# A change to a kernel

A Trainium2 kernel in Tile. Each change is traced through the code before it is run; then its result is given, and at the end why.

## The inputs

From the reference program:

~~~python
D_MODEL = 1024
BATCH = 1
SEQ = 1024
DEPTH = 1
DEC_BATCH = 8
DEC_SEQ = 8
PAST_LEN = 2048
PAGE_SIZE = 128
N_Q_HEADS = 8
N_KV_HEADS = 2
GROUP = N_Q_HEADS // N_KV_HEADS
HEAD_DIM = 64
WINDOW = 128
N_BUCKETS = 32
MAX_DISTANCE = 128
ATTN_WIDTH = N_Q_HEADS * HEAD_DIM
KV_WIDTH = N_KV_HEADS * HEAD_DIM
HG_HEADS = 4
HG_KDIM = 128
HG_VDIM = 128
HG_WIDTH = HG_HEADS * HG_KDIM
HG_VWIDTH = HG_HEADS * HG_VDIM
HG_CHUNK = 64
D_FF = 2816
EPS = 1e-6
F_TINY = 1e-30
SPLIT_SIZES = (ATTN_WIDTH, KV_WIDTH, KV_WIDTH, HG_WIDTH, HG_WIDTH, HG_VWIDTH, HG_VWIDTH, D_MODEL, D_MODEL)
IN_WIDTH = sum(SPLIT_SIZES)
kernel_name = "hybrid_swa_sink_hgrn2_macaron_step"
_first_inputs = setup_inputs
~~~

The reference program's inputs, by name, type and shape:

~~~text
x_prompt: float32 [1, 1024, 1024]
x_sample: float32 [8, 8, 1024]
cache_win_k: float32 [1, 8, 128, 2, 64]
cache_win_v: float32 [1, 8, 128, 2, 64]
state_hgrn: float32 [1, 8, 4, 128, 128]
ffn1_norm: float32 [1, 1024]
ffn1_w1: float32 [1, 1024, 2816]
ffn1_w3: float32 [1, 1024, 2816]
ffn1_w2: float32 [1, 2816, 1024]
mix_norm: float32 [1, 1024]
w_in: float32 [1, 1024, 4864]
q_norm: float32 [1, 64]
k_norm: float32 [1, 64]
sinks: float32 [1, 8]
rel_bias_table: float32 [32, 8]
hgrn_lb_logits: float32 [2, 512]
hg_norm: float32 [1, 128]
w_up_attn: float32 [1, 512, 1024]
w_up_hgrn: float32 [1, 512, 1024]
w_out: float32 [1, 1024, 1024]
ffn2_norm: float32 [1, 1024]
ffn2_w1: float32 [1, 1024, 2816]
ffn2_w3: float32 [1, 1024, 2816]
ffn2_w2: float32 [1, 2816, 1024]
~~~

## The kernel

This version passes the check below. Parts that the changes do not touch are left out, as marked.

~~~python
from contextlib import ExitStack
import concourse.bass as bass
import concourse.tile as tile
from concourse import mybir
from concourse.masks import make_identity
F32 = mybir.dt.float32
F32R = mybir.dt.float32r
AF = mybir.ActivationFunctionType
ALU = mybir.AluOpType
AX = mybir.AxisListType
P = 128
D = 1024
KC = D // P
NP = 1024
NS = 64
NT = NP + NS
DFF = 2816
NF = DFF // P
EPS = 1e-6
HQ = 8
HD = 64
HH = 4
SCALE = HD ** -0.5
NEG = -3.0e38
F_TINY = 1e-30
SB = 6
GATES_A = range(13)
FA, FB, FH = 3.8, 3.8, 3.8
TK = 2
NS_, NL = 0.8, 1.2
U8 = mybir.dt.uint8
RANGES = ((0, 384), (384, 384), (768, 320))
class Layer:
    def __init__(self, tc, ctx, io):
        self.tc, self.nc, self.io = tc, tc.nc, io
        nc = self.nc
        self.cp = ctx.enter_context(tc.tile_pool(name="cp", bufs=1))
        self.pg = ctx.enter_context(tc.tile_pool(name="pg", bufs=1))
        self.ps = ctx.enter_context(tc.tile_pool(name="ps", bufs=8, space=bass.MemoryType.PSUM))
        self.n = 0
        self.clk = 0.0
        self.debt = 0.0
        self.later = []
        self.todo = []
        self.weng = nc.gpsimd
        self.pre = None
        cp = self.cp
        self.ident = cp.tile([P, P], F32, name="ident")
        make_identity(nc, self.ident)
        self.ones = cp.tile([P, P], F32, name="ones")
        nc.vector.memset(self.ones, 1.0)
    def t(self, tag, shape, dt=F32, bufs=None, name=None):
        self.n += 1
        return self.pg.tile(shape, dt, tag=tag, bufs=bufs, name=f"{name or tag}_{self.n}")
    def psum(self, shape=(P, 512)):
        self.n += 1
        return self.ps.tile(list(shape), F32, tag="ps", name=f"ps_{self.n}")
    def page(self, tag, dt=F32):
        bufs = {"h": 8, "p": 6}[tag]
        return self.t(tag, [P, NT], dt, bufs)
    def u_tiles(self, r):
        n = RANGES[r][1]
        return tuple(self.t(f"u{r}", [P, KC, n], F32R, 2) for _ in range(2))
    def us(self, r):
        self.force(("n", r))
        return [(self.u[r][0][:, k, :], self.u[r][1][:, k, :]) for k in range(KC)]
    def split(self, hi, lo, src, eng=None):
        nc = self.nc
        nc.scalar.copy(out=hi, in_=src)
        (eng or nc.vector).tensor_tensor(out=lo, in0=src, in1=hi.bitcast(F32), op=ALU.subtract)
    def weight(self, src, tag, nb):
        nc = self.nc
        shape = [P] + list(src.shape[1:])
        raw = self.t("raw", shape, F32, 2)
        nc.sync.dma_start(out=raw, in_=src)
        hi = self.t(tag, shape, F32R, nb, name=tag + "h")
        lo = self.t(tag, shape, F32R, nb, name=tag + "l")
        self.split(hi, lo, raw, self.weng)
        return hi, lo
    def defer(self, us, fn, key=None):
        self.later.append((self.clk + us, self.n, fn, key))
        self.n += 1
    def tick(self):
        while self.later:
            d = min(self.later, key=lambda x: x[:2])
            if d[0] > self.clk:
                return
            self.later.remove(d)
            d[2]()
    def force(self, key=None):
        while True:
            ds = [x for x in self.later if key is None or x[3] == key]
            if not ds:
                return
            d = min(ds, key=lambda x: x[:2])
            self.later.remove(d)
            d[2]()
    def fill(self, us):
        self.debt += us
        while self.todo and self.debt > 1.9:
            start = self.clk
            self.todo.pop(0)()
            self.debt -= self.clk - start
    def need(self, unit):
        while unit in self.todo:
            self.todo.pop(0)()
    def mm3(self, out, pairs):
        nc = self.nc
        n = len(pairs)
        for i, ((wh, wl), (uh, ul)) in enumerate(pairs):
            nc.tensor.matmul(out, lhsT=wh, rhs=uh, start=(i == 0), stop=False)
            nc.tensor.matmul(out, lhsT=wh, rhs=ul, start=False, stop=False)
            nc.tensor.matmul(out, lhsT=wl, rhs=uh, start=False, stop=(i == n - 1))
            self.clk += 3 * out.shape[-1] / 2400
            if i % TK == TK - 1 or i == n - 1:
                self.tick()
    def rstd(self, ss, shape, inv_n, tag):
        nc = self.nc
        if shape[1] > 64:
            v, r = (self.t("s", [P, 384], F32, SB, name=tag + x)[:shape[0], :shape[1]] for x in "vr")
        else:
            v, r = (self.t(tag + x, [P, shape[1]], F32, 2)[:shape[0]] for x in "vr")
        nc.vector.tensor_scalar(out=v, in0=ss, scalar1=inv_n, scalar2=EPS, op0=ALU.mult, op1=ALU.add)
        nc.scalar.activation(out=r, in_=v, func=AF.Sqrt)
        nc.vector.reciprocal(out=r, in_=r)
        nc.vector.tensor_tensor(out=v, in0=v, in1=r, op=ALU.mult)
        nc.vector.tensor_tensor(out=v, in0=v, in1=r, op=ALU.mult)
        nc.vector.tensor_scalar(out=v, in0=v, scalar1=-0.5, scalar2=1.5, op0=ALU.mult, op1=ALU.add)
        nc.vector.tensor_tensor(out=r, in0=r, in1=v, op=ALU.mult)
        return r
    def load_x(self, weights):
        nc, io = self.nc, self.io
        self.u = [self.u_tiles(r) for r in range(3)]
        self.xp = io["x_prompt"].rearrange("a t d -> (a t) d")
        self.xs = io["x_sample"].rearrange("b t d -> (b t) d")
        grow = self.t("p", [1, D], F32, 6, name="grow")
        nc.scalar.dma_start(out=grow, in_=io["ffn1_norm"])
        gb = self.t("p", [P, D], F32, 6, name="gb")
        for j in range(2):
            pg = self.psum()
            nc.tensor.matmul(pg, lhsT=self.ones[0:1, :], rhs=grow[:, j * 512:(j + 1) * 512], start=True, stop=True)
            nc.vector.tensor_copy(out=gb[:, j * 512:(j + 1) * 512], in_=pg)
        self.h = [self.page("h") for _ in range(KC)]
        warm = self.t("ss", [P, 3], F32, 3)
        nc.scalar.activation(out=warm, in_=self.ones[:, 0:3], func=AF.Sqrt)
        due = iter((2.0, 2.0, 6.0, 10.0, 10.0, 14.0))
        for r in range(3):
            ss = self.t("ss", [P, 3], F32, 3)
            if r == 2:
                nc.vector.memset(ss, 1.0)
            xs = []
            for j in range(3):
                i = r * 3 + j
                m = P if i < 8 else NS
                x = self.t("wb", [P, D], F32, 6, name="x")
                nc.sync.dma_start(out=x[:m], in_=self.xp[i * P:(i + 1) * P, :] if i < 8 else self.xs)
                jk = self.t("p", [P, D], F32, 6, name="jk")
                nc.scalar.activation(out=jk[:m], in_=x[:m], func=AF.Square, accum_out=ss[:m, j:j + 1])
                (nc.gpsimd if r or j == 1 else nc.vector).tensor_tensor(out=jk[:m], in0=x[:m], in1=gb[:m], op=ALU.mult)
                xs.append((jk, m, x))
            rr = self.rstd(ss, [P, 3], 1.0 / D, "x")
            if r == 0:
# ... lines 163 to 171 left out
    def load_part(self, r, j, x, m, rr):
# ... lines 173 to 176 left out
        for half in range(2):
            pu = self.psum((P, 4, P))
            for c in range(4):
                k = half * 4 + c
                nc.tensor.transpose(pu[:, c, :m], x[:m, k * P:(k + 1) * P], self.ident[:m, :m])
            ks = slice(half * 4, half * 4 + 4)
            (nc.vector.tensor_copy if half else nc.scalar.copy)(out=uh[:, ks, c0:c0 + m], in_=pu[:, :, :m])
            nc.vector.tensor_tensor(out=ul[:, ks, c0:c0 + m], in0=pu[:, :, :m], in1=uh[:, ks, c0:c0 + m].bitcast(F32), op=ALU.subtract)
    def load_h(self):
        nc = self.nc
        def load(i):
            m = P if i < 8 else NS
            x = self.t("wb", [P, D], F32, 6, name="x")
            nc.sync.dma_start(out=x[:m], in_=self.xp[i * P:(i + 1) * P, :] if i < 8 else self.xs)
            for half in range(2):
                self.defer(6.0 + 2 * half, lambda half=half: self.h_part(i, x, half), "h")
        for i in range(3, 9):
            self.defer(4.0 * i, lambda i=i: load(i), "h")
    def h_part(self, i, x, half):
        nc = self.nc
        m = P if i < 8 else NS
        ph = self.psum((P, 4, P))
        for c in range(4):
            k = half * 4 + c
            nc.tensor.transpose(ph[:, c, :m], x[:m, k * P:(k + 1) * P], self.ident[:m, :m])
        for c in range(4):
            k = half * 4 + c
            (nc.scalar.copy if c % 2 else nc.vector.tensor_copy)(out=self.h[k][:, i * P:i * P + m], in_=ph[:, c, :m])
    def norm_square(self, g, r, k, fresh=False):
# ... lines 206 to 214 left out
        def sums():
            for b, o in enumerate(offs):
                nc.tensor.matmul(pss[:, b:b + 1], lhsT=sq[:, o:o + P], rhs=self.ones[:, 0:1], start=(k == 0 and b == 0), stop=(k == KC - 1), skip_group_check=True)
        def root():
            rr = self.rstd(pss[:, :3], [P, 3], 1.0 / D, "n")
            dg = self.t("s", [P, 384], F32, SB, name="dg")
            for b, o in enumerate(offs):
                nc.vector.tensor_scalar(out=dg[:, b * P:(b + 1) * P], in0=self.ident, scalar1=rr[:, b:b + 1], scalar2=None, op0=ALU.mult)
            self.defer(4.5, lambda: apply(dg), key)
        def apply(dg):
            pr = self.psum()
            for b, o in enumerate(offs):
                nc.tensor.matmul(pr[:, o:o + P], lhsT=self.ones, rhs=dg[:, b * P:(b + 1) * P], start=True, stop=True, skip_group_check=True)
            rb = self.t("s", [P, 384], F32, SB, name="rb")[:, :n]
            nc.scalar.copy(out=rb, in_=pr[:, :n])
# ... lines 230 to 232 left out
            def high(k):
                w = self.t("s", [P, 384], F32, SB, name="w")[:, :n]
                (nc.vector if k % 3 == 0 else nc.gpsimd).tensor_tensor(out=w, in0=self.h[k][:, r0:r0 + n], in1=rb, op=ALU.mult)
                nc.scalar.activation(out=uh[:, k, :], in_=w, func=AF.Copy, scale=g[:, k:k + 1])
                self.defer(NL, lambda: low(k, w), key)
            def low(k, w):
                nc.vector.scalar_tensor_tensor(out=ul[:, k, :], in0=w, scalar=g[:, k:k + 1], in1=uh[:, k, :].bitcast(F32), op0=ALU.mult, op1=ALU.subtract)
# ... lines 240 to 244 left out
    def w13(self, w1, w3, f):
        return [self.weight(w.rearrange("a (k p) f -> p (a k) f", p=P)[:, :, f * P:(f + 1) * P], "wa", 6) for w in (w1, w3)]
    def ffn(self, w1, w3, w2_, after_chunk=None, after_first=None):
        nc = self.nc
        def stage_a(f):
# ... lines 250 to 252 left out
            for r, (r0, n) in enumerate(RANGES):
                sl = slice(r0, r0 + n)
                pa, pb = self.psum(), self.psum()
                us = self.us(r)
# ... lines 257 to 264 left out
    def two_stage(self, nf, stage_a, w2, scale, after_chunk, after_first=None):
        nc = self.nc
        w2 = w2.rearrange("a (k p) d -> p (a k) d", p=P)
        G = 2
        def stage_b(fs, ps, last):
            self.force("h")
            w = [self.weight(w2[:, f, :].rearrange("p (k d) -> p k d", k=KC), "wb", 6) for f in fs]
            for r, (r0, n) in enumerate(RANGES):
                sl = slice(r0, r0 + n)
                for k in range(KC):
                    po = self.psum()
                    self.mm3(po[:, :n], [((w[i][0][:, k], w[i][1][:, k]), (ps[i][0][:, sl], ps[i][1][:, sl])) for i in range(len(fs))])
                    nc.vector.scalar_tensor_tensor(out=self.h[k][:, sl], in0=po[:, :n], scalar=scale, in1=self.h[k][:, sl], op0=ALU.mult, op1=ALU.add)
                    if last:
                        after_chunk(r, k)
        pend = []
        for f in range(nf):
            pend.append((f, stage_a(f)))
            if f == 0 and after_first:
                after_first()
            if len(pend) == G + 1:
                stage_b([x[0] for x in pend[:G]], [x[1] for x in pend[:G]], False)
                pend = pend[G:]
        while pend:
            now, pend = pend[:G], pend[G:]
            stage_b([x[0] for x in now], [x[1] for x in now], not pend)
# ... lines 291 to 295 left out
        def part(half):
            for j, c0 in enumerate(range(r0, r0 + n, P)):
                m = min(P, r0 + n - c0)
                y = self.t("p", [P, 512], F32, 6, name="y")
                pt = self.psum((P, 4, P))
                for c in range(4):
                    nc.tensor.transpose(pt[:m, c, :], self.h[half * 4 + c][:, c0:c0 + m], self.ident)
                (nc.scalar.copy if (j + half) % 2 else nc.vector.tensor_copy)(out=y[:m], in_=pt[:m].rearrange("p a b -> p (a b)"))
                nc.sync.dma_start(out=(yp[c0:c0 + m, :] if c0 < NP else ys)[:, half * 512:(half + 1) * 512], in_=y[:m])
        if k % 4 == 3:
            self.defer(1.5, lambda: part(k // 4))
    def column(self, name, n):
        c = self.cp.tile([P, n], F32, name="c_" + name)
        with self.nc.allow_non_contiguous_dma(reason="gains"):
            self.nc.scalar.dma_start(out=c, in_=self.io[name].rearrange("a (k p) -> p (a k)", p=P))
        return c
    def make_bias_rows(self):
        nc, io = self.nc, self.io
        tb = self.cp.tile([32, HQ], F32, name="tb")
# ... lines 315 to 323 left out
        for h in range(HQ):
            pr = self.psum()
            nc.tensor.matmul(pr[:, :384], lhsT=lt[:, h, :], rhs=oh, start=True, stop=True)
            r = self.t("s", [P, 384], F32, SB)
            nc.any.tensor_copy(out=r, in_=pr[:, :384])
            nc.sync.dma_start(out=rv[:, h, :], in_=r)
    def small_consts(self):
        nc, io, cp = self.nc, self.io, self.cp
        self.sink_b = cp.tile([P, HQ], F32, name="sink_b")
        nc.scalar.dma_start(out=self.sink_b, in_=io["sinks"].to_broadcast([P, HQ]))
        self.kn_b = cp.tile([P, HD], F32, name="kn_b")
        nc.scalar.dma_start(out=self.kn_b, in_=io["k_norm"].to_broadcast([P, HD]))
        self.qn = cp.tile([P, 1], F32, name="qn")
        self.hg = cp.tile([P, 1], F32, name="hg")
        with nc.allow_non_contiguous_dma(reason="gains"):
            for j in range(2):
                nc.scalar.dma_start(out=self.qn[j * HD:(j + 1) * HD, :], in_=io["q_norm"].rearrange("a d -> d a"))
            nc.scalar.dma_start(out=self.hg, in_=io["hg_norm"].rearrange("a d -> d a"))
        self.bones2 = cp.tile([P, 2], F32, name="bones2")
        nc.scalar.dma_start(out=self.bones2, in_=io["c_bones2"])
        self.sink_s = cp.tile([P, 2], F32, name="sink_s")
# ... lines 345 to 351 left out
        lg = cp.tile([P, 2, HH], F32, name="lg")
# ... lines 353 to 355 left out
        self.lb = cp.tile([P, HH], F32, name="lb")
        self.omlb = cp.tile([P, HH], F32, name="omlb")
        mx = cp.tile([P, HH], F32, name="lbmx")
# ... lines 359 to 366 left out
    def proj_units(self, load, evac):
        w = []
        def unit(r):
            if not w:
                w.extend(load())
            r0, n = RANGES[r]
            pa = self.psum()
            self.mm3(pa[:, :n], [((w[0][:, k], w[1][:, k]), u) for k, u in enumerate(self.us(r))])
            evac(pa[:, :n], r0, n)
        return [lambda r=r: unit(r) for r in range(3)]
    def w_in(self, c0):
        return self.weight(self.win[:, :, c0:c0 + P], "wa", 6)
    def proj_tok_units(self, c0, evac):
        ws = []
        def unit(i):
            if not ws:
                ws.extend(self.weight(self.win[:, 4 * j:4 * j + 4, c0:c0 + 256], "wa", 6) for j in range(2))
            m = P if i < 8 else NS
            sl = slice(i % 3 * P, i % 3 * P + m)
            pa = self.psum()
            self.mm3(pa[:m, :256], [((u[0][:, sl], u[1][:, sl]), (ws[k // 4][0][:, k % 4], ws[k // 4][1][:, k % 4])) for k, u in enumerate(self.us(i // 3))])
            evac(i, pa[:m, :256], m)
        return [lambda i=i: unit(i) for i in range(9)]
    def keys_values(self):
        nc, io = self.nc, self.io
        self.kT = self.page("h")
        self.v = self.t("wb", [P, 8, P], F32, 6, name="v")
        kna = self.t("wb", [P, 8, P], F32, 6, name="kna")
        def evac(i, pa, m):
            ss = self.t("kss", [P, 2], F32, 2)
            for kv in range(2):
                jk = self.t("s", [P, 384], F32, SB, name="jk")
                nc.scalar.activation(out=jk[:m, :HD], in_=pa[:, kv * HD:(kv + 1) * HD], func=AF.Square, accum_out=ss[:m, kv:kv + 1])
            r = self.rstd(ss[:m], [m, 2], 1.0 / HD, "k")
            kn = kna[:, i, :] if i < 8 else self.t("s", [P, 384], F32, SB, name="kn")
            for kv in range(2):
                nc.vector.scalar_tensor_tensor(out=kn[:m, kv * HD:(kv + 1) * HD], in0=pa[:, kv * HD:(kv + 1) * HD], scalar=r[:, kv:kv + 1], in1=self.kn_b[:m], op0=ALU.mult, op1=ALU.mult)
            vt = self.v[:, i, :] if i < 8 else self.v_s
            nc.scalar.copy(out=vt, in_=pa[:, P:2 * P])
# ... lines 406 to 411 left out
            def back():
                pt = self.psum()
                nc.tensor.transpose(pt[:, :m], kn[:m, :P], self.ident[:m, :m])
                nc.scalar.copy(out=self.kT[:, i * P:i * P + m], in_=pt[:, :m])
            self.defer(6.0, back, "k")
        for unit in self.proj_tok_units(512, evac):
            unit()
        for name in ("k", "v"):
            nc.scalar.dma_start(
# ... lines 421 to 423 left out
    def queries(self):
# ... lines 425 to 427 left out
        for c in range(4):
            def load(c=c):
                raw = self.t("raw", [P, KC, 2, HD], F32, 2)
                for j in range(2):
                    nc.sync.dma_start(out=raw[:, :, j, :], in_=self.win[:, :, j * 256 + c * HD:j * 256 + (c + 1) * HD])
                hi = self.t("wa", [P, KC, P], F32R, 6, name="wah")
                lo = self.t("wa", [P, KC, P], F32R, 6, name="wal")
                self.split(hi, lo, raw.rearrange("p k a b -> p k (a b)"))
                return hi, lo
            def evac(pa, r0, n, c=c):
                sq = self.t("s", [P, 384], F32, SB, name="sqq")
                nc.scalar.activation(out=sq[:, :n], in_=pa, func=AF.Square)
                nc.vector.tensor_scalar(out=self.q[c][:, r0:r0 + n], in0=pa, scalar1=self.qn, scalar2=None, op0=ALU.mult)
                nb = n // P
                def sums():
                    pss = self.psum()
                    for b in range(nb):
                        nc.tensor.matmul(pss[:, 2 * b:2 * b + 2], lhsT=sq[:, b * P:(b + 1) * P], rhs=self.bones2, start=True, stop=True)
                    nc.vector.tensor_copy(out=ssq[:, r0 // P:r0 // P + nb, :, c], in_=pss[:, :2 * nb].rearrange("p (b k) -> p b k", k=2))
                    if n % P:
                        pb = self.psum()
                        nc.tensor.matmul(pb[:, :NS], lhsT=self.bones128, rhs=sq[:, nb * P:n], start=True, stop=True)
                        nc.vector.tensor_copy(out=sss[:, c, :], in_=pb[:, :NS])
                self.defer(2.0, sums, "q")
            for unit in self.proj_units(load, evac):
                unit()
        self.fill(3.0)
        self.force("q")
        self.force("k")
        self.rs = self.rstd(ssq.rearrange("p b k c -> p (b k c)"), [P, 64], 1.0 / HD, "q")
        nc.vector.tensor_scalar(out=self.rs, in0=self.rs, scalar1=SCALE, scalar2=None, op0=ALU.mult)
        rss = self.rstd(sss.rearrange("p c n -> p (c n)"), [P, 4 * NS], 1.0 / HD, "s")
        for c in range(4):
            nc.vector.scalar_tensor_tensor(
                out=self.qs[:, :, c, :], in0=self.q[c][:, NP:].rearrange("p (b t) -> p b t", t=8), scalar=SCALE,
                in1=rss[:, c * NS:(c + 1) * NS].rearrange("p (b t) -> p b t", t=8), op0=ALU.mult, op1=ALU.mult)
    def softmax(self, st, sink, g, tag):
        nc = self.nc
        mx = self.t(tag + "mx", [P, g], F32, 6)
        nm = self.t(tag + "nm", [P, g], F32, 6)
        es = self.t(tag + "es", [P, g], F32, 6)
        den = self.t(tag + "dn", [P, g], F32, 6)
        nc.vector.tensor_reduce(out=mx, in_=st, axis=AX.X, op=ALU.max)
        nc.vector.tensor_tensor(out=mx, in0=mx, in1=sink, op=ALU.max)
        nc.vector.tensor_scalar(out=nm, in0=mx, scalar1=-1.0, scalar2=None, op0=ALU.mult)
        nc.vector.tensor_tensor(out=es, in0=sink, in1=mx, op=ALU.subtract)
        nc.scalar.activation(out=es, in_=es, func=AF.Exp)
        for c in range(g):
            nc.scalar.activation(out=st[:, c, :], in_=st[:, c, :], func=AF.Exp, bias=nm[:, c:c + 1], accum_out=den[:, c:c + 1])
        nc.vector.tensor_tensor(out=den, in0=den, in1=es, op=ALU.add)
        nc.vector.reciprocal(out=den, in_=den)
        return den
    def scores(self, blk):
        nc = self.nc
        w = 256 if blk else P
        k0 = (blk - 1) * P if blk else 0
        q0 = blk * P
        sts = []
        for kv in range(2):
            hs = slice(kv * HD, (kv + 1) * HD)
            st = self.t("p", [P, 4, w], F32, 6, name="st")
            for cp in range(2):
                pq = self.psum((P, 2, 256))
                for i in range(2):
                    c = 2 * cp + i
                    nc.tensor.matmul(pq[:, i, :w], lhsT=self.q[c][hs, q0:q0 + P], rhs=self.kT[hs, k0:k0 + w], start=True, stop=True)
                for i in range(2):
                    c = 2 * cp + i
                    h = kv * 4 + c
                    nc.vector.scalar_tensor_tensor(
                        out=st[:, c, :], in0=pq[:, i, :w], scalar=self.rs[:, blk * 8 + h:blk * 8 + h + 1],
                        in1=self.bias[h // 4][:, h % 4, 256 - w:], op0=ALU.mult, op1=ALU.add)
            sts.append((st, self.softmax(st, self.sink_b[:, kv * 4:kv * 4 + 4], 4, "a")))
            self.fill(FA)
        return sts
    def attend(self, blk, sts):
        nc = self.nc
        nj = 2 if blk else 1
        k0 = blk - 1 if blk else 0
        q0 = blk * P
        pts = []
        for kv in range(2):
            pT = self.t("p", [P, nj, 4, P], F32, 6, name="pT")
            for j in range(nj):
                pp = self.psum((P, 4, P))
                for c in range(4):
                    nc.tensor.transpose(pp[:, c, :], sts[kv][0][:, c, j * P:(j + 1) * P], self.ident)
                (nc.scalar.copy if j else nc.vector.tensor_copy)(out=pT[:, j], in_=pp)
            pts.append(pT)
            self.fill(FB)
        o = self.t("o", [P, 4, 2, HD], F32, 1)
        for kv in range(2):
            hs = slice(kv * HD, (kv + 1) * HD)
            po = self.psum((P, 4, HD + HD))
            for c in range(4):
                for j in range(nj):
                    nc.tensor.matmul(po[:, c, :HD], lhsT=pts[kv][:, j, c, :], rhs=self.v[:, k0 + j, hs], start=(j == 0), stop=(j == nj - 1))
            nc.vector.tensor_tensor(out=o[:, :, kv, :], in0=po[:, :, :HD], in1=sts[kv][1].unsqueeze(2).to_broadcast([P, 4, HD]), op=ALU.mult)
        def back():
            pt = self.psum((P, 4, P))
            for c in range(4):
                nc.tensor.transpose(pt[:, c, :], o[:, c].rearrange("p k d -> p (k d)"), self.ident)
            for c in range(4):
                nc.scalar.copy(out=self.q[c][:, q0:q0 + P], in_=pt[:, c, :])
        self.defer(2.0, back, "o")
        self.fill(FB)
    def attend_sample(self):
        nc, io = self.nc, self.io
        e4 = self.t("p", [8, 4, P], F32, 6, name="e4")
        nc.scalar.dma_start(out=e4, in_=io["c_e4"])
        kc = self.t("wb", [P, 8, P], F32, 6, name="kc")
        vc = self.t("wb", [P, 8, P], F32, 6, name="vc")
        nc.scalar.dma_start(out=kc, in_=io["cache_win_k"].rearrange("a b j k d -> j (a b) (k d)"))
        nc.scalar.dma_start(out=vc, in_=io["cache_win_v"].rearrange("a b j k d -> j (a b) (k d)"))
        kcT = self.t("wb", [P, 8, P], F32, 6, name="kcT")
        for g in range(2):
            pp = self.psum((P, 4, P))
            for b in range(4):
                nc.tensor.transpose(pp[:, b, :], kc[:, g * 4 + b, :], self.ident)
            nc.scalar.copy(out=kcT[:, g * 4:g * 4 + 4, :], in_=pp)
        pb = self.psum((P, 2, 256))
        for kv in range(2):
            for c in range(4):
                nc.tensor.matmul(pb[:, kv, :136], lhsT=e4[:, c, :], rhs=self.bias[kv][0:8, c, 0:136], start=(c == 0), stop=(c == 3))
        bc = self.t("p", [P, 2, P], F32, 6, name="bc")
        bn = self.t("p", [P, 2, 2, NS], F32, 6, name="bn")
        nc.scalar.copy(out=bc, in_=pb[:, :, :P])
        nc.vector.memset(bn, NEG)
        for b in range(8):
            hf, rows = b // 4, slice((b % 4) * 32, (b % 4) * 32 + 32)
            nc.vector.tensor_copy(out=bn[rows, hf, :, b * 8:b * 8 + 8], in_=pb[rows, :, P:P + 8])
        po = self.psum((P, 2, 2, HD))
        rden = {}
        for kv in range(2):
            hs = slice(kv * HD, (kv + 1) * HD)
            pq = self.psum((P, 2, 256))
            for hf in range(2):
                for b in range(4):
                    nc.tensor.matmul(pq[b * 32:(b + 1) * 32, hf, :P], lhsT=self.qs[hs, hf * 4 + b].rearrange("p c t -> p (c t)"),
                                     rhs=kcT[hs, hf * 4 + b, :], start=True, stop=True)
                nc.tensor.matmul(pq[:, hf, P:P + NS], lhsT=self.qs[hs, hf * 4:hf * 4 + 4].rearrange("p b c t -> p (b c t)"),
                                 rhs=self.kT[hs, NP:NT], start=True, stop=True)
            st = self.t("p", [P, 2, P + NS], F32, 6, name="sst")
            for hf in range(2):
                nc.vector.tensor_tensor(out=st[:, hf, :P], in0=pq[:, hf, :P], in1=bc[:, kv, :], op=ALU.add)
                nc.vector.tensor_tensor(out=st[:, hf, P:], in0=pq[:, hf, P:P + NS], in1=bn[:, hf, kv, :], op=ALU.add)
            rden[kv] = self.softmax(st, self.sink_s[:, kv:kv + 1].to_broadcast([P, 2]), 2, "b")
            self.fill(6.0)
            pT = self.t("p", [P, 2, 2, P], F32, 6, name="spT")
            pp = self.psum((P, 2, 2, P))
            for hf in range(2):
                nc.tensor.transpose(pp[:, hf, 0, :], st[:, hf, :P], self.ident)
                nc.tensor.transpose(pp[:NS, hf, 1, :], st[:, hf, P:], self.ident)
                nc.scalar.copy(out=pT[:, hf, 0, :], in_=pp[:, hf, 0, :])
                nc.scalar.copy(out=pT[:NS, hf, 1, :], in_=pp[:NS, hf, 1, :])
            self.fill(3.0)
            for hf in range(2):
                nc.tensor.matmul(po[:, hf, kv, :], lhsT=pT[:NS, hf, 1, :], rhs=self.v_s[:, hs], start=True, stop=False, skip_group_check=True)
                for b in range(4):
                    nc.tensor.matmul(po[b * 32:(b + 1) * 32, hf, kv, :], lhsT=pT[:, hf, 0, b * 32:(b + 1) * 32],
                                     rhs=vc[:, hf * 4 + b, hs], start=False, stop=(b == 3), skip_group_check=True)
        o = self.t("o", [P, 4, 2, HD], F32, 1)
        for kv in range(2):
            nc.vector.tensor_tensor(out=o[:, :2, kv, :], in0=po[:, :, kv, :], in1=rden[kv].unsqueeze(2).to_broadcast([P, 2, HD]), op=ALU.mult)
        self.fill(2.0)
        pt = self.psum((P, 2, P))
# ... lines 594 to 598 left out
    def attention(self):
# ... lines 600 to 608 left out
        prev = None
        for blk in range(8):
            sts = self.scores(blk)
            if prev is not None:
                self.attend(blk - 1, prev)
            prev = sts
        self.attend(7, prev)
        self.force("o")
# ... lines 617 to 619 left out
    def hgrn_values(self, pair):
        nc = self.nc
        vs, vp = [], []
        def evac(i, pa, m):
            if not vs:
                vs.extend(self.t("wb", [P, 8, P], F32, 6, name="hv") for _ in range(2))
                vp.extend(self.t("hvs", [P, P], F32, 4) for _ in range(2))
            if i < 8:
                for j in range(2):
                    nc.any.tensor_copy(out=vs[j][:, i, :], in_=pa[:, j * P:(j + 1) * P])
            else:
                t = self.t("s", [P, 384], F32, SB, name="hvt")
                nc.any.tensor_copy(out=t[:m, :256], in_=pa)
                pp = self.psum()
                nc.tensor.matmul(pp[:, :256], lhsT=self.epad, rhs=t[:m, :256], start=True, stop=True)
                for j in range(2):
                    nc.any.tensor_copy(out=vp[j], in_=pp[:, j * P:(j + 1) * P])
        return (vs, vp), self.proj_tok_units(1792 + pair * 256, evac)
    def hgrn_proj(self, h):
        nc = self.nc
        tiles = []
        def alloc():
            tiles.extend(self.hgrn_tiles())
        def evac_q(pa, r0, n):
            if not tiles:
                alloc()
            qf, ke, f, qx, qff, kef, ff = tiles
            e = min(n, NP - 1 - r0)
            nc.scalar.activation(out=qff[:, r0 + 1:r0 + 1 + e], in_=pa[:, :e], func=AF.Silu)
            if r0 + n > NP:
                nc.scalar.activation(out=qx[:, 2, 15:16], in_=pa[:, e:e + 1], func=AF.Silu)
                nc.scalar.activation(out=qf[:, 8, :].rearrange("p (b t) -> p b t", t=16)[:, :, 1:9],
                                     in_=pa[:, e + 1:].rearrange("p (b t) -> p b t", t=8), func=AF.Silu)
        def evac_f(pa, r0, n):
            qf, ke, f, qx, qff, kef, ff = tiles
            e = min(n, NP - r0)
            sg = self.t("s", [P, 384], F32, SB, name="sg")
            nc.scalar.activation(out=sg[:, :n], in_=pa, func=AF.Sigmoid)
            nc.vector.tensor_scalar(out=sg[:, :n], in0=sg[:, :n], scalar1=self.omlb[:, h:h + 1], scalar2=self.lb[:, h:h + 1], op0=ALU.mult, op1=ALU.add)
            parts = [(kef[:, r0:r0 + e], ff[:, r0:r0 + e], sg[:, :e])]
            if e < n:
                sv = [x[:, 8, :].rearrange("p (b t) -> p b t", t=16)[:, :, 0:8] for x in (ke, f)]
                parts.append((sv[0], sv[1], sg[:, e:n].rearrange("p (b t) -> p b t", t=8)))
            for ko, fo, s in parts:
                nc.vector.tensor_scalar(out=ko, in0=s, scalar1=-1.0, scalar2=1.0, op0=ALU.mult, op1=ALU.add)
                nc.vector.tensor_scalar(out=fo, in0=s, scalar1=F_TINY, scalar2=None, op0=ALU.max)
        units = self.proj_units(lambda: self.w_in(768 + h * P), evac_q) + self.proj_units(lambda: self.w_in(1280 + h * P), evac_f)
        return tiles, units
    def hgrn_tiles(self):
        nc = self.nc
# ... lines 670 to 672 left out
        qx = self.t("qx", [P, 3, P], F32, 1)
# ... lines 674 to 682 left out
    def hgrn_head(self, h, tiles, v, vp):
        nc, io = self.nc, self.io
        qf, ke, f, qx, qff, kef, ff = tiles
        at = self.attT[h % 2]
        for lv in range(7):
# ... lines 688 to 692 left out
            for c in range(8):
                nc.tensor.matmul(pl[:, c], lhsT=ke[:, c, :], rhs=qv[:, c, :, 1, :], start=True, stop=True)
            av = at.rearrange("p c (b two m) -> p c b two m", two=2, m=m)
            mk = self.lmask[:, lv, :].rearrange("p (b m) -> p b m", m=m)
            nc.vector.copy_predicated(out=av[:, :8, :, 1, :].rearrange("p c b m -> p (c b) m"),
                                      mask=self.lmask8(lv, m, nb), data=pl.rearrange("p c b m -> p (c b) m"))
            if nch == 9:
                p9 = self.psum((P, nb, m)) if nb * m == 512 else self.psum()[:, :64].rearrange("p (b m) -> p b m", m=m)
                nc.tensor.matmul(p9, lhsT=ke[:, 8, :], rhs=qv[:, 8, :, 1, :], start=True, stop=True)
                nc.vector.copy_predicated(out=av[:, 8, :, 1, :], mask=mk, data=p9)
            q3 = qff[:, :nch * P].rearrange("p (b two m) -> p b two m", two=2, m=m)
# ... lines 704 to 709 left out
            nc.vector.tensor_tensor(out=tl, in0=tl, in1=tu, op=ALU.mult)
            self.fill(FH)
        s = self.t("wb", [P, 8, P], F32, 6, name="st8")
        kt = self.t("h", [P, 9, P], F32, 8, name="kt")
        for g in range(3):
# ... lines 715 to 718 left out
            nc.any.tensor_copy(out=kt[:, cs[0]:cs[-1] + 1, :], in_=pp[:, :len(cs), :])
        self.fill(FH)
        for g in range(2):
            pu = self.psum((P, 4, P))
            for c in range(4):
                nc.tensor.matmul(pu[:, c, :], lhsT=kt[:, g * 4 + c, :], rhs=v[:, g * 4 + c, :], start=True, stop=True)
            for i in range(4):
                c = g * 4 + i
# ... lines 727 to 732 left out
        nc.sync.dma_start(out=s0, in_=io["state_hgrn"][0, :, h].rearrange("b k v -> k b v"))
        self.fill(FH)
        on = self.t("h", [P, 9, P], F32, 8, name="on")
        ss = self.t("oss", [P, 9], F32, 2)
        pos = []
        for g in range(2):
            po = self.psum((P, 4, P))
            for i in range(4):
                c = g * 4 + i
                nc.tensor.matmul(po[:, i, :], lhsT=at[:, c, :], rhs=v[:, c, :], start=True, stop=(c == 0))
                if c:
                    nc.tensor.matmul(po[:, i, :], lhsT=qf[:, c, :], rhs=s[:, c - 1, :], start=False, stop=True)
            pos.append(po)
        px = self.psum()
        q8 = qf[:, 8, :].rearrange("p (b two t) -> p b two t", two=2, t=16)
        for j in range(2):
            nc.vector.tensor_copy(out=qx[:, j, :].rearrange("p (b two t) -> p b two t", two=2, t=16)[:, :, j, :], in_=q8[:, :, j, :])
        nc.tensor.matmul(px[:, :P], lhsT=at[:, 8, :], rhs=vp, start=True, stop=False, skip_group_check=True)
        nc.tensor.matmul(px[:32, :P], lhsT=qx[:, 2, :32], rhs=s[:, 7, :], start=False, stop=False, skip_group_check=True)
        for b in range(8):
            r = slice((b // 2) * 32, (b // 2) * 32 + 32)
            nc.tensor.matmul(px[r, :P], lhsT=qx[:, b % 2, r], rhs=s0[:, b, :], start=False, stop=(b == 7), skip_group_check=True)
        pos.append(px.rearrange("p (c v) -> p c v", v=P))
        for c in range(9):
            jk = self.t("s", [P, 384], F32, SB, name="jk")
            nc.scalar.activation(out=jk[:, :P], in_=pos[c // 4][:, c % 4, :], func=AF.Square, accum_out=ss[:, c:c + 1])
        r = self.rstd(ss, [P, 9], 1.0 / P, "o")
        for g in range(3):
            n = 4 if g < 2 else 1
            nc.vector.tensor_tensor(out=on[:, g * 4:g * 4 + n, :], in0=pos[g][:, :n, :], in1=r[:, g * 4:g * 4 + n].unsqueeze(2).to_broadcast([P, n, P]), op=ALU.mult)
        self.fill(FH)
        vm = self.t("h", [P, 8, P], F32, 8, name="vm")
        for b in range(8):
            nc.any.tensor_scalar(out=vm[:, b, :], in0=vp, scalar1=self.bmask[:, b:b + 1], scalar2=None, op0=ALU.mult)
        tot = f[:, 8, :].rearrange("p (b t) -> p b t", t=16)[:, :, 0]
        for g in range(2):
            pn = self.psum((P, 4, P))
            nc.tensor.matmul(pn, lhsT=kt[:, 8, :], rhs=vm[:, g * 4:g * 4 + 4, :], start=True, stop=True)
            for i in range(4):
                b = g * 4 + i
                nc.vector.scalar_tensor_tensor(out=vm[:, b, :], in0=s0[:, b, :], scalar=tot[:, b:b + 1], in1=pn[:, i, :], op0=ALU.mult, op1=ALU.add)
        nc.sync.dma_start(out=io["sample_state"][0, :, h].rearrange("b k v -> k b v"), in_=vm)
        self.fill(FH)
        ot = self.page("h")
        for g in range(3):
            n = 4 if g < 2 else 1
            pt = self.psum((P, 4, P))
            for i in range(n):
                nc.tensor.transpose(pt[:, i, :], on[:, g * 4 + i, :], self.ident)
            pf = pt.rearrange("p a b -> p (a b)")
            if g == 0:
                nc.scalar.activation(out=ot[:, 0:511], in_=pf[:, 1:512], func=AF.Copy, scale=self.hg)
            elif g == 1:
                nc.scalar.activation(out=ot[:, 511:1023], in_=pf, func=AF.Copy, scale=self.hg)
            else:
                nc.scalar.activation(out=ot[:, 1023:1024], in_=pf[:, 15:16], func=AF.Copy, scale=self.hg)
                nc.scalar.activation(out=ot[:, NP:].rearrange("p (b t) -> p b t", t=8),
                                     in_=pf[:, :P].rearrange("p (b t) -> p b t", t=16)[:, :, 1:9], func=AF.Copy, scale=self.hg)
        nc.sync.dma_start(out=self.or_d[h], in_=ot)
    def lmask8(self, lv, m, nb):
        return self.lmask[:, lv, :].rearrange("p (b m) -> p b m", m=m).unsqueeze(1).to_broadcast([P, 8, nb, m])
    def hgrn(self):
        nc = self.nc
        self.or_d = self.tc.dram_tile([HH, P, NT], F32, name="or_d")
        self.attT = [self.t("h", [P, 9, P], F32, 8, name="attT") for _ in range(2)]
        for a in self.attT:
            nc.gpsimd.memset(a, 0.0)
        for h in range(HH):
            self.need(self.hu[h][1][-1])
            self.need(self.hv[h // 2][1][-1])
            vs, vp = self.hv[h // 2][0]
            self.hgrn_head(h, self.hu[h][0], vs[h % 2], vp[h % 2])
    def plan(self):
        nc = self.nc
        self.gate_d = self.tc.dram_tile([20, P, NT], F32, name="gate_d")
        def gate(j):
            def evac(pa, r0, n):
                t = self.t("s", [P, 384], F32, SB, name="gt")
                nc.any.tensor_copy(out=t[:, :n], in_=pa)
                nc.sync.dma_start(out=self.gate_d[j][:, r0:r0 + n], in_=t[:, :n])
            return self.proj_units(lambda: self.w_in(2304 + j * P), evac)
        g = [gate(j) for j in range(20)]
        self.hu = [self.hgrn_proj(h) for h in range(HH)]
        self.hv = [self.hgrn_values(p) for p in range(2)]
        todo = []
        for j in GATES_A:
            todo += g[j]
        todo += self.hv[0][1] + self.hu[0][1]
        todo += g[GATES_A[-1] + 1] + self.hu[1][1] + g[GATES_A[-1] + 2]
        todo += self.hv[1][1] + self.hu[2][1] + g[GATES_A[-1] + 3] + self.hu[3][1]
        rest = g[GATES_A[-1] + 4:]
        for x in rest[:-3]:
            todo += x
        for r in range(3):
            todo += [x[r] for x in rest[-3:]]
        self.todo = todo
    def gated_load(self, r, c):
        nc = self.nc
        r0, n = RANGES[r]
        sl = slice(r0, r0 + n)
        x = self.t("wb", [P, 2, 384], F32, 6, name="gx")[:, :, :n]
        for j in range(2):
            src = self.att_d[2 * c + j] if c < 2 else (self.or_d, self.gate_d)[j][c - 2]
            nc.sync.dma_start(out=x[:, j, :], in_=src[:, sl])
        if c >= 2:
            nc.scalar.activation(out=x[:, 1, :], in_=x[:, 1, :], func=AF.Silu)
            nc.vector.tensor_tensor(out=x[:, 0, :], in0=x[:, 0, :], in1=x[:, 1, :], op=ALU.mult)
        self.gx[r, c] = x
    def gated(self, r):
        for c in range(6):
            if (r, c) not in self.gx:
                self.gated_load(r, c)
        self.u[r] = self.u_tiles(r)
        uh, ul = self.u[r]
        for c in range(6):
            x = self.gx.pop((r, c))
            if c < 2:
                self.split(uh[:, 2 * c:2 * c + 2, :], ul[:, 2 * c:2 * c + 2, :], x)
            else:
                self.split(uh[:, c + 2, :], ul[:, c + 2, :], x[:, 0, :])
    def mix(self, after_chunk):
        nc, io = self.nc, self.io
        self.weng = nc.gpsimd
        self.win = io["w_in"].rearrange("a (k p) c -> p (a k) c", p=P)
        mp = self.t("h", [P, 9 * P], F32, 8, name="mp")
        mc = mp[:, 0:264]
        nc.scalar.dma_start(out=mc, in_=io["c_mix"])
        self.qs = mp[:, 264:520].rearrange("p (b c t) -> p b c t", b=8, c=4)
        self.sss = mp[:, 520:776].rearrange("p (c n) -> p c n", c=4)
        self.v_s = mp[:NS, 776:904]
        self.ssq = mp[:, 904:968].rearrange("p (b k c) -> p b k c", b=8, k=2)
        self.bones128, self.bmask = mc[:, :P], mc[:, 2 * P:2 * P + 8]
        self.epad = mc[:NS, P:2 * P]
        self.lmask = mp[:, 968:1080].bitcast(U8).rearrange("p (l t) -> p l t", l=7)
        lm = self.t("p", [P, 7, 64], F32, 6, name="lm")
        nc.scalar.dma_start(out=lm, in_=io["c_lmask"])
        nc.vector.tensor_copy(out=self.lmask, in_=lm)
        h_d = self.tc.dram_tile([KC, P, NT], F32, name="h_d")
        for k in range(KC):
            nc.scalar.dma_start(out=h_d[k], in_=self.h[k])
        self.gx = {}
        self.plan()
        self.attention()
        self.hgrn()
        for c in range(5):
            self.gated_load(0, c)
# ... lines 879 to 881 left out
        def up_weights(c):
            raw = self.t("raw", [P, 8, P], F32, 2)
            cs = slice(c * P, (c + 1) * P)
            for j in range(2):
                nc.sync.dma_start(out=raw[j * HD:(j + 1) * HD, 0:4, :],
                                  in_=wa_[:, j * 256:(j + 1) * 256, cs].rearrange("a (k p) d -> p (a k) d", p=HD))
            nc.sync.dma_start(out=raw[:, 4:8, :], in_=wr_[:, :, cs])
            hi = self.t("wa", [P, KC, P], F32R, 6, name="wuh")
            lo = self.t("wa", [P, KC, P], F32R, 6, name="wul")
            self.split(hi, lo, raw)
            return hi, lo, self.page("p", F32R), self.page("p", F32R)
        def stage_a_range(c, r, hi, lo, ph, pl):
            r0, n = RANGES[r]
            sl = slice(r0, r0 + n)
            us = self.us(r)
            ms = []
            for j in range(2):
# ... lines 899 to 903 left out
                nc.vector.tensor_tensor(out=g, in0=g, in1=pa[:, :n], op=ALU.mult)
                ms.append(g)
            nc.vector.tensor_tensor(out=ms[0], in0=ms[0], in1=ms[1], op=ALU.add)
            self.split(ph[:, sl], pl[:, sl], ms[0])
# ... lines 908 to 917 left out
        def stage_a(c):
            w = early.pop(c, None)
            if w is None:
                w = up_weights(c)
                for r in range(3):
                    stage_a_range(c, r, *w)
            return w[2:]
        self.weng = nc.vector
        self.two_stage(8, stage_a, io["w_out"], 1.0, after_chunk)
def body(tc, io):
    with ExitStack() as ctx:
        L = Layer(tc, ctx, io)
        L.weng = tc.nc.vector
        def weights():
            L.pre = L.w13(io["ffn1_w1"], io["ffn1_w3"], 0)
        L.load_x(weights)
        g2, g3 = L.column("mix_norm", KC), L.column("ffn2_norm", KC)
        def first():
            L.load_h()
            L.small_consts()
            L.make_bias_rows()
        L.ffn(io["ffn1_w1"], io["ffn1_w3"], io["ffn1_w2"], after_chunk=lambda r, k: L.norm_square(g2, r, k), after_first=first)
        L.mix(lambda r, k: L.norm_square(g3, r, k, fresh=True))
        L.ffn(io["ffn2_w1"], io["ffn2_w3"], io["ffn2_w2"], after_chunk=L.store_y)
        L.force()
def constants():
# ... lines 944 to 954 left out
    r = np.arange(P)
    bones2 = (r[:, None] // HD == np.arange(2)[None]).astype(np.float32)
    e4 = np.zeros((8, 4, P), np.float32)
    for row in range(P):
        e4[row % 8, row // 8 % 4, row] = 1
    mixc = np.zeros((P, 264), np.float32)
    mixc[:, :P] = r[:, None] // HD == r[None] // HD
    for t in range(NS):
        mixc[t, P + t // 8 * 16 + t % 8] = 1
# ... lines 964 to 970 left out
_INS = [
# ... lines 972 to 975 left out
_OUTS = [
# ... lines 977 to 980 left out
def kernel(**inputs):
# ... lines 982 to 987 left out
    for name, a in {**given, **constants()}.items():
        arrays[f"in_{name}"] = a
        io[name] = nc.dram_tensor(f"in_{name}", a.shape, mybir.dt.from_np(a.dtype), kind="ExternalInput").ap()
    for name, shape in _OUTS:
        io[name] = nc.dram_tensor(f"out_{name}", shape, F32, kind="ExternalOutput").ap()
# ... lines 993 to 997 left out
~~~

## The check

Each version is built for the chip and then run in the instruction-level simulator with its race detector on. The run must end, and the outputs must be finite and agree with the reference within bounds. A version can fail by a data race, a semaphore race, a deadlock, NaN or inf, wrong values, a read of memory that it has not written, or a refusal by the build. The simulator fills memory that was never written with NaN and refuses most reads of bytes that still belong to an earlier tile. Tile gives a tile its slot at its first write; tiles of one tag take their slots in the order in which the code first writes them, while other ready work may be reordered; a deadlock over slots is found when the kernel is built.

## Change 1, to the kernel above

~~~diff
--- before.py
+++ after.py
@@ -24,8 +24,7 @@
 NEG = -3.0e38
 F_TINY = 1e-30
 SB = 6
-GATES_A = range(13)
-FA, FB, FH = 3.8, 3.8, 3.8
+FA, FB, FH = 2.0, 2.0, 4.0
 TK = 2
 NS_, NL = 0.8, 1.2
 U8 = mybir.dt.uint8
@@ -101,9 +100,11 @@
             start = self.clk
             self.todo.pop(0)()
             self.debt -= self.clk - start
-    def need(self, unit):
-        while unit in self.todo:
-            self.todo.pop(0)()
+    def need(self, units):
+        for unit in units:
+            if unit in self.todo:
+                self.todo.remove(unit)
+                unit()
     def mm3(self, out, pairs):
         nc = self.nc
         n = len(pairs)
@@ -482,22 +483,24 @@
         w = 256 if blk else P
         k0 = (blk - 1) * P if blk else 0
         q0 = blk * P
-        sts = []
-        for kv in range(2):
-            hs = slice(kv * HD, (kv + 1) * HD)
-            st = self.t("p", [P, 4, w], F32, 6, name="st")
-            for cp in range(2):
-                pq = self.psum((P, 2, 256))
-                for i in range(2):
-                    c = 2 * cp + i
-                    nc.tensor.matmul(pq[:, i, :w], lhsT=self.q[c][hs, q0:q0 + P], rhs=self.kT[hs, k0:k0 + w], start=True, stop=True)
+        st = [self.t("p", [P, 4, w], F32, 6, name="st") for _ in range(2)]
+        for cp in range(2):
+            pq = [self.psum((P, 2, 256)) for _ in range(2)]
+            for i in range(2):
+                c = 2 * cp + i
+                for kv in range(2):
+                    hs = slice(kv * HD, (kv + 1) * HD)
+                    nc.tensor.matmul(pq[kv][:, i, :w], lhsT=self.q[c][hs, q0:q0 + P], rhs=self.kT[hs, k0:k0 + w], start=True, stop=True)
+            for kv in range(2):
                 for i in range(2):
                     c = 2 * cp + i
                     h = kv * 4 + c
                     nc.vector.scalar_tensor_tensor(
-                        out=st[:, c, :], in0=pq[:, i, :w], scalar=self.rs[:, blk * 8 + h:blk * 8 + h + 1],
+                        out=st[kv][:, c, :], in0=pq[kv][:, i, :w], scalar=self.rs[:, blk * 8 + h:blk * 8 + h + 1],
                         in1=self.bias[h // 4][:, h % 4, 256 - w:], op0=ALU.mult, op1=ALU.add)
-            sts.append((st, self.softmax(st, self.sink_b[:, kv * 4:kv * 4 + 4], 4, "a")))
+        sts = []
+        for kv in range(2):
+            sts.append((st[kv], self.softmax(st[kv], self.sink_b[:, kv * 4:kv * 4 + 4], 4, "a")))
             self.fill(FA)
         return sts
     def attend(self, blk, sts):
@@ -798,8 +801,13 @@
         for a in self.attT:
             nc.gpsimd.memset(a, 0.0)
         for h in range(HH):
-            self.need(self.hu[h][1][-1])
-            self.need(self.hv[h // 2][1][-1])
+            first = self.hv[h // 2][1] if h % 2 == 0 else []
+            first = first + self.hu[h][1]
+            if h == 0:
+                self.todo = first + self.todo
+            self.need(first)
+            if h + 1 < HH:
+                self.todo = (self.hv[(h + 1) // 2][1] if h % 2 else []) + self.hu[h + 1][1] + self.todo
             vs, vp = self.hv[h // 2][0]
             self.hgrn_head(h, self.hu[h][0], vs[h % 2], vp[h % 2])
     def plan(self):
@@ -814,18 +822,8 @@
         g = [gate(j) for j in range(20)]
         self.hu = [self.hgrn_proj(h) for h in range(HH)]
         self.hv = [self.hgrn_values(p) for p in range(2)]
-        todo = []
-        for j in GATES_A:
-            todo += g[j]
-        todo += self.hv[0][1] + self.hu[0][1]
-        todo += g[GATES_A[-1] + 1] + self.hu[1][1] + g[GATES_A[-1] + 2]
-        todo += self.hv[1][1] + self.hu[2][1] + g[GATES_A[-1] + 3] + self.hu[3][1]
-        rest = g[GATES_A[-1] + 4:]
-        for x in rest[:-3]:
-            todo += x
-        for r in range(3):
-            todo += [x[r] for x in rest[-3:]]
-        self.todo = todo
+        self.todo = [x for j in range(17) for x in g[j]]
+        self.todo += [g[j][r] for r in range(3) for j in range(17, 20)]
     def gated_load(self, r, c):
         nc = self.nc
         r0, n = RANGES[r]
~~~

### Trace

1. The diff, in order.
- Constants: `GATES_A` goes; `FA, FB, FH` become 2.0, 2.0, 4.0. This only alters where `fill` pops units.
- `need`: takes a list, removes each listed unit from `todo` and runs it, instead of popping everything up to one unit.
- `scores`: two `st` tiles (tag `p`, 6 slots) and two `pq` tiles (tag `ps`, 8 banks) per `cp`; the matmuls alternate `kv`; both softmaxes come after both score loops.
- `hgrn`: puts the projections of head h+1 at the front of `todo`; head 0 runs its own at once. Tags `wa`, `wb`, `hvs`, `qx`, `s`, `ps` are touched in a new order.
- `plan`: `todo` holds gates 0..16 in full, then 17..19 interleaved by range.

2. `scores` indices. For blk 0, w=128, k0=0; for blk 1, w=256, k0=0; for blk 7, w=256, k0=768, q0=896. For cp=0, c is 0,1; for cp=1, c is 2,3. Each (kv, c) pair is multiplied once into `pq[kv][:, i, :w]` and evacuated once into `st[kv][:, c, :]` with h = kv*4+c, so column `blk * 8 + h` of `rs` and `bias[h // 4]` match the old pairing. The inner loops reuse the names `kv` and `c` but recompute `c` and `h` before use. `sts` is appended in kv order, so `attend` finds `sts[kv]` where it did.

3. Do the alternating matmuls collide in PSUM? kv=0 uses operand partitions 0..63 and kv=1 uses 64..127, so neighbouring matmuls are on different row tiles and may run at once. The Trainium skill's PSUM page states that two TensorE writes from different row tiles of one tiling mode to one bank × quadrant raise a collision. Here `pq = [self.psum((P, 2, 256)) for _ in range(2)]` gives each row tile its own tile: 2*256*4 = 2048 bytes, exactly one bank. Two live tiles never share a bank. Inside one `pq[kv]`, i=0 and i=1 use the same row tile. The collision suspicion ends at that line.

4. Flags in the bank. The second `start=True` in `pq[kv]` clears the bits of the first half, but each half is one complete product with `stop=True`, and nothing later accumulates on it. The data stay.

5. `p` slots. First writes go st[0], st[1] (the DVE evacuations of cp=0 in kv order). At blk 1: previous st 2 + new st 2 = 4; `attend(0)` adds pT 2, total 6 of 6. At blk 2 the two old st and two pT have had all their readers written earlier in the code, so they free. The peak is the same at blk 7. The `a*` tags have 6 slots; two denominators of the previous block and two new ones are live. No cycle.

6. Is `softmax` reading complete tiles? `tensor_reduce` over `st` now follows all of cp=0 and cp=1, all four c written for width w. Yes.

7. `hgrn`, first trip. h=0: `first` = hv[0] (9 units) + hu[0] (6 units); `self.todo = first + self.todo`, then `need(first)` runs each and removes it. Lambdas compare by identity, so `remove` takes the right one. `hv[0][0]` and `hu[0][0]` are lists filled in place by the evacuations (`vs.extend`, `tiles.extend`), and they are unpacked only afterwards. `evac_f` unpacks `tiles` after `evac_q` has filled it, since the q units come first.

8. Middle and last trips. After h=0's need, `todo` gets hu[1] in front. Before head 1, need covers hu[1]; then hv[1] + hu[2] are prepended. Before head 2, `first` = hv[1] + hu[2]; then hu[3]. For h=3 nothing is prepended. If fill ran only some units, need finishes the others in order. Every head has its inputs written in code order before use.

9. A half-done gate. Its closure holds two `wa` tiles whose later readers are now behind hv and hu. hv takes four `wa` (hi and lo for two halves): 2 + 4 = 6 of 6. Next, hu needs two, after hv's readers are written. Only the front gate can be partial at that time. Could gates 17..19, holding six `wa` between them after their r=0 units, start before hu[3]? Gate cost is 24*1064/2400 = 10.6 µs. Printed attention-side fills give 3 + 20 + 40*2.0 = 103; head 0 gives about 44 − 21 = 23, head 1 about 0, head 2 about 23: about 149, or 14 gates before head 3. They do not start early.

10. `wb` slots. Attention's printed lines use v, kna, kc, vc, kcT; hv[0] now arrives only after all their printed readers. In head 1: hv[0] 2, hv[1] 2, `st8`, and at most one `s0`-like tile (its allocation is left out) make 6. Head 1's hv[1] also came first in its fills in the old plan, at roughly the same place. `hvs` has 4 slots for 2+2. This fits as far as the printed lines show.

11. `qx` has one slot. hu[1] now starts at head 0's first fill, so its `qx` is first written in the code before head 0's last `qx` reads. Does that lock? Head 0's reads need `at`, `vp`, `s`, `s0`, `qf`, none of which depend on hu[1]'s `qx`. The waiting q unit of r=2 can hold one PSUM tile until then, plus `pos` 2 and `px` 1: well below 8. The f units do not write `qx`. Other ready work passes it, so the slot frees. The tags of qf, ke and f are left out; the old plan's work totals (138 µs of gates, 44 µs of head 0, 10.6 µs of gate) also put hu[1] inside head 0, so two live sets are already required there.

12. `h` slots: the printed tiles mp, attT 2, kt, on, vm, ot make 7 of 8 in a head, and attention's pages end before. attT is first written before hu[0]'s tiles; with 8 slots no wait on a later tile shows.

13. Leftover units. Todo totals 213 + 64 + 23 = 300 µs against 103 + 176 = 279 of fills, so about 21 µs of gates 17..19 (ranges 1, 2) may remain after `hgrn`. The old plan left about 2 µs. `us(r)` reads `self.u[r]` at call time, and `gated` replaces `self.u[r]`, so a late unit must run before `gated(r)` of its range. The lines after `gated_load(0, c)` that drain `todo` are left out; the range-interleaved tail is kept, as such draining would want. `gated_load(0, c)`, c to 5, reads gates 0..3, long done. Hidden calls of `need` or `GATES_A` cannot be seen either.

14. Weighing. The printed lines show no race, no slot cycle and no lost write. The riskiest new access is the pair of concurrent row tiles in `scores`, closed by the separate `pq` tiles. What remains is the hidden draining of the longer remainder, where wrong values would be possible, and slot pressure in unseen tiles. A pass is the forecast.

Verdict before the run: it passes the check (chance of passing: 81 in 100).

### Result

The version passed the check.

## Why change 1 passed

A near version deadlocked:

~~~text
DeadlockException: Deadlock detected!
Tile wah_1639_11526 (needed by I-11528, InstTensorCopy from kernel.py::68) is waiting for a slot of tag 'wa' of pool 'pg' (bufs=6); all of that tag's slots are held by wah_1594_11257, wah_1602_11312, wah_1623_11408, wal_1595_11258, wal_1603_11313, wal_1624_11409.
Tile raw_1668_11874 (needed by I-11875, InstDMACopy from kernel.py::74) is waiting for a slot of tag 'raw' of pool 'pg' (bufs=2); all of that tag's slots are held by raw_1638_11524, raw_1641_11530.
Tile qx_1675_11908 (needed by I-11912, InstMemset from kernel.py::680) is waiting for a slot of tag 'qx' of pool 'pg' (bufs=1); all of that tag's slots are held by qx_1565_10964.
[cut]
~~~

From that version to this one:

~~~diff
--- before.py
+++ after.py
@@ -25,5 +25,5 @@
 F_TINY = 1e-30
 SB = 6
-FA, FB, FH = 3.8, 3.8, 3.8
+FA, FB, FH = 2.0, 2.0, 4.0
 TK = 2
 NS_, NL = 0.8, 1.2
~~~

The place most likely to break was tag `wa`. `plan` interleaves gates 17..19 by range, so after their range 0 units they hold three hi/lo pairs, all six slots. If `hgrn` then prepends `self.hv[(h + 1) // 2][1]` or `self.hu[h + 1][1]`, those units need `wa` before the gates' last reads are written.

The near version differs only in `FA, FB, FH`. With 3.8, printed fills before `hgrn` give 3 + 20 + 40*3.8 = 175 µs. Head 0 gives 41.8, of which hu[1] takes 21.8, so gate work reaches about 195.0 µs. At 10.88 µs a gate, gates 17..19 start at 185.0 and the last of them loads its weights at 192.6, where the remaining debt of 2.4 is still above the 1.9 that `fill` asks for. The message agrees: `wah_1594`, `wah_1602`, `wah_1623` and three `wal` tiles hold `wa`. `wah_1639` waits, likely hv[1], since `raw_1638` and `raw_1641` fit its two weights. The gates' remaining units stand behind hv[1]; likely their PSUM tiles must also follow its tiles.

With `FA, FB, FH = 2.0, 2.0, 4.0`, gate work by the printed fills is about 147 µs before head 3, thirteen and a half gates. No interleaved gate starts until head 3, where nothing more is prepended. The deciding rule, six slots and first writes in code order, comes from the code and Tile.

The trace in hindsight. Step 9 decided it: it asked whether gates 17..19 could hold all six `wa` before hu[3], and its answer stands. Its gate cost is false: `24*1064/2400` should use the 1088 columns of `RANGES`, so a gate costs 10.88 µs and `hu` 21.8, and the sum before head 3 is 103 + 22 - 1 + 22, about 147 µs. Step 13 inherits the error: the work is 306 µs, not 300, so by the printed fills about 27 µs may remain, with range 0 of gates 18 and 19 among it and not only ranges 1 and 2. Its 2 µs for the old plan also leaves out the roughly 11 µs that the old `need` ran without charging `debt`; by the printed fills nothing was left there. Another false step: step 13 says "c to 5, reads gates 0..3"; the loop is `for c in range(5)`, so c ends at 4 and `c - 2` gives gates 0..2. Its conclusion stands. Steps 10, 11, 12 and 13 rested partly on left-out lines: the `s0` allocation, `hgrn_tiles`, and the draining of `todo`; the fill sums also assume that the left-out lines of `attention` and `hgrn_head` add no fill and skip none. The pass settles, for the simulator, the longer remainder and the unseen slot pressure. The row-tile order in `scores` was not run on a chip.

To carry over. When a change prepends work to a queue whose units keep weight tiles across several units, sum the fill budget up to each prepend and count the slots that half-done units hold there. A tuning constant can decide between a pass and a slot deadlock.
